# A change to a kernel

A Trainium2 kernel in Tile. Each change is traced through the code before it is run; then its result is given, and at the end why.

## The inputs

From the reference program:

~~~python
D_MODEL = 2048
BATCH = 1
SEQ = 256
DEPTH = 1
PLE_DIM = 256
D_CONV = D_MODEL // 2
CONV_K = 3
D_REC = D_MODEL // 2
HG_HEAD_DIM = 128
HG_HEADS = D_REC // HG_HEAD_DIM
HG_VDIM = D_REC // HG_HEADS
CHUNK = 64
EPS = 1e-6
LB_FLOOR = 1e-30
IN_SPLITS = [D_CONV, D_CONV, D_CONV, D_CONV,
             D_REC, D_REC, D_REC, D_REC,
             D_MODEL, D_MODEL]
IN_COLS = sum(IN_SPLITS)
kernel_name = "hybrid_shortconv_hgrn2_gated_merge"
_drawn_inputs = setup_inputs
def setup_inputs(seed: int = 0) -> dict:
    key = jax.random.key(seed)
    ks = jax.random.split(key, 16)
    f32 = jnp.float32
    nrm = lambda k, shp: jax.random.normal(k, shp, f32)
    return {
        "x": nrm(ks[0], (BATCH, SEQ, D_MODEL)),
        "p": nrm(ks[1], (DEPTH, BATCH, SEQ, PLE_DIM)),
        "norm_mix_g": 1.0 + 0.02 * nrm(ks[2], (DEPTH, D_MODEL)),
        "w_in": nrm(ks[3], (DEPTH, D_MODEL, IN_COLS)) * D_MODEL ** -0.5,
        "conv_w": nrm(ks[4], (DEPTH, CONV_K, D_CONV)) * CONV_K ** -0.5,
        "lb_param": 0.1 * nrm(ks[5], (DEPTH, D_REC)),
        "hg_norm_g": 1.0 + 0.02 * nrm(ks[6], (DEPTH, D_REC)),
        "w_a_out": nrm(ks[7], (DEPTH, D_CONV, D_MODEL)) * D_CONV ** -0.5,
        "w_b_out": nrm(ks[8], (DEPTH, D_REC, D_MODEL)) * D_REC ** -0.5,
        "w_o": nrm(ks[9], (DEPTH, D_MODEL, D_MODEL)) * D_MODEL ** -0.5,
        "ple_norm_g": 1.0 + 0.02 * nrm(ks[10], (DEPTH, D_MODEL)),
        "w_ple_gate": nrm(ks[11], (DEPTH, D_MODEL, D_MODEL)) * D_MODEL ** -0.5,
        "w_ple_proj": nrm(ks[12], (DEPTH, PLE_DIM, D_MODEL)) * PLE_DIM ** -0.5,
        "final_norm_g": 1.0 + 0.02 * nrm(ks[13], (D_MODEL,)),
    }
def setup_inputs(seed=0):
    import zlib
    import numpy as np
    out = dict(_drawn_inputs(seed))
    spreads = {}
    factors = {'norm_mix_g': 4.066,
     'hg_norm_g': 64.0,
     'ple_norm_g': 64.0,
     'final_norm_g': 7.689,
     'p': 8.0,
     'w_ple_gate': 8.0,
     'w_ple_proj': 8.0}
    for name, (base, spread) in spreads.items():
        noise = np.random.default_rng([zlib.crc32(name.encode()), seed]).standard_normal(out[name].shape)
        drawn = base * np.exp(spread * noise) if base else spread * noise
        out[name] = __import__('jax').numpy.asarray(drawn.astype(out[name].dtype))
    for name, factor in factors.items():
        out[name] = (out[name] * factor).astype(out[name].dtype)
    return out
~~~

## The kernel

This version passes the check below. Parts that the changes do not touch are left out, as marked.

~~~python
from contextlib import ExitStack
import numpy as np
import concourse.bass as bass
import concourse.tile as tile
from concourse import mybir
from concourse._compat import with_exitstack
F32 = mybir.dt.float32
F32R = mybir.dt.float32r
AF = mybir.ActivationFunctionType
ALU = mybir.AluOpType
PSUM = bass.MemoryType.PSUM
P = 128
T = 256
NT = T // P
D = 2048
KT = D // P
DC = 1024
DR = 1024
NH = 8
CW = 512
PLE = 256
EPS = 1e-6
WARM = 8
LB_FLOOR = 1e-30
LB_MAX = 1.0 - 1e-6
SCAN = 64
LEVELS = [32, 16, 8, 4]
NARROW, Q = len(LEVELS), 32
_FIELD = {"c": 0, "b": 2, "xa": 4, "za": 6, "q": 8, "f": 10, "iv": 12, "og": 14, "ga": 16, "gb": 20}
IN_ORDER = [(n, j) for j in range(2) for n in ("f", "q", "iv", "og", "c", "xa", "za", "b")]
IN_ORDER += [(n, j) for j in range(4) for n in ("ga", "gb")]
PRM_GMIX, PRM_GPLE, PRM_GHG, PRM_LB, PRM_CONV = 0, 16, 32, 40, 48
PRM_N = 72
PAD_CONST, PAD_SMALL = 8, 64
@with_exitstack
def hybrid_kernel(ctx, tc, xT, x, pT, prm, gfin, masks, w_in, w_a, w_b, w_o, w_pg, w_pp, out):
    nc = tc.nc
    const = ctx.enter_context(tc.tile_pool(name="const", bufs=1))
    wp = ctx.enter_context(tc.tile_pool(name="wp", bufs=1))
    small = ctx.enter_context(tc.tile_pool(name="small", bufs=1))
    ps = ctx.enter_context(tc.tile_pool(name="ps", bufs=1, space=PSUM))
    big = ctx.enter_context(tc.tile_pool(name="big", bufs=1))
    dram = ctx.enter_context(tc.tile_pool(name="dram", bufs=1, space=bass.MemoryType.DRAM))
    pools, closers = {}, {}
    def open_pool(name, side):
        closers[name] = ExitStack()
        pools[name] = closers[name].enter_context(
            tc.tile_pool(name=name, bufs=1, side=side, reuse_waits="tile")
        )
    def close_pool(name):
        closers.pop(name).close()
        del pools[name]
    open_pool("branch", "right")
    open_pool("tmp1", "right")
    state = {"tmp": "tmp1"}
    uid = [0]
    def nm(s):
        uid[0] += 1
        return f"{s}_{uid[0]}"
    def t4(tag="t4", bufs=None):
        bufs = bufs or {"tmp1": 8, "tmp2": 5, "tmp3": 5}[state["tmp"]]
        return pools[state["tmp"]].tile([P, 1024], F32, tag=tag, bufs=bufs, name=nm(tag))
    def bank(tag):
        return ps.tile([P, CW], F32, tag=tag, bufs=4, name=nm(tag))
    def sc(n, tag="sc", bufs=12):
        return small.tile([P, n], F32, tag=tag, bufs=bufs, name=nm(tag))
    stream = []
    loaded = {}
    parts = {}
    def raw_of(pos):
        q = pos // 2
        if q not in loaded:
            loaded[q] = wp.tile([P, 2, 2 * CW], F32, tag="raw", bufs=3, name=nm("raw"))
        return loaded[q]
    def load(pos):
        q = pos // 2
        if q not in loaded:
            raw = raw_of(pos)
            w, g, c = stream[2 * q]
            if q < APART // 2:
                for i in range(2):
                    w, g, c = stream[2 * q + i]
                    nc.sync.dma_start(out=raw[:, i, :], in_=w[g, :, c, :])
            else:
                nc.sync.dma_start(out=raw, in_=w[g, :, c : c + 2, :])
    def split(pos, halves=(0, 1)):
        load(pos)
        src = raw_of(pos)[:, pos % 2, :]
        pool, n = (pools["late"], 6) if pos >= gate and (pos - gate) % 10 >= 4 else (wp, 4)
        if pos not in parts:
            parts[pos] = tuple(
                pool.tile([P, 2 * CW], F32R, tag=tag, bufs=n, name=nm(tag)) for tag in ("whi", "wlo")
            )
        hi, lo = parts[pos]
        s = slice(halves[0] * CW, (halves[-1] + 1) * CW)
        a = nc.scalar.activation(out=hi[:, s], in_=src[:, s], func=AF.Copy)
        v = nc.vector.tensor_tensor(
            out=lo[:, s], in0=src[:, s], in1=hi[:, s].bitcast(F32), op=ALU.subtract
        )
        state["splits"] = (a.ins, v.ins)
    groups = [("PP", j, w_pp, j, "pT") for j in range(4)]
    for n, (kind, j) in enumerate(IN_ORDER):
        groups.append((kind, j, w_in, n, "hT"))
        if kind == "gb":
            groups.append(("A", j, w_a, j, "yaT"))
            groups.append(("B", j, w_b, j, "ybT"))
    groups += [("O", j, w_o, j, "mT") for j in range(4)]
    groups += [("PG", j, w_pg, j, "x1T") for j in range(4)]
    steps = []
    for gi, (kind, j, w, g, op) in enumerate(groups):
        for c in range(w.shape[2]):
            stream.append((w, g, c))
            steps.append((gi, c))
    last_group = len(steps) - w_pg.shape[2]
    gate = len(steps) - 4 * w_pg.shape[2]
    LEAD, AHEAD = 3, 4
    FIRST = 4
    TOKENS, NORM = FIRST + 6, FIRST + 10
    APART = 16
    prm_t = const.tile([P, PRM_N], F32, name="prm_t")
    praw = pools["tmp1"].tile([P, 1024], F32, tag="X", bufs=4, name="praw")[:, : 2 * T]
    pop = pools["tmp1"].tile([P, 1024], F32R, tag="X", bufs=4, name="pop")
    pop = pop.rearrange("p (w k t) -> p w k t", w=2, k=2)
    state["pT"] = (pop[:, 0], pop[:, 1])
    xraw = [t4() for _ in range(4)]
    def load_x(k, n):
        nc.sync.dma_start(
            out=xraw[k // 4].rearrange("p (k t) -> p k t", k=4)[:, k % 4 : k % 4 + n, :], in_=xT[:, k : k + n, :]
        )
    def load_half(pos, i, eng):
        w, g, c = stream[pos]
        s = slice(i * CW, (i + 1) * CW)
        eng.dma_start(out=raw_of(pos)[:, pos % 2, s], in_=w[g, :, c, s])
    load_half(0, 0, nc.scalar)
    for k in range(2):
        nc.sync.dma_start(out=praw[:, k * T : (k + 1) * T], in_=pT[:, k, :])
    load_half(0, 1, nc.scalar)
    for i in range(2):
        load_half(1, i, nc.sync)
    nc.sync.dma_start(out=prm_t, in_=prm)
    for c in (2, 3):
        for i in range(2):
            load_half(c, i, nc.sync)
    for c in (0, 1):
        for i in range(2):
            load_half(FIRST + c, i, nc.sync)
        load_x(2 * c, 2)
    load_x(4, 2)
    load_x(6, 2)
    if PAD_CONST:
        nc.gpsimd.memset(const.tile([P, PAD_CONST], F32, name="pad"), 0.0)
    if PAD_SMALL:
        nc.gpsimd.memset(small.tile([P, PAD_SMALL], F32, name="pad_small"), 0.0)
    mhalf = const.tile([P, 8], F32, name="mhalf")
    nc.gpsimd.memset(mhalf, -0.5)
    nc.scalar.activation(out=sc(8, "table", 1), in_=mhalf, func=AF.Exp)
    carry = const.tile([P, T], F32, name="carry")
    nc.gpsimd.memset(carry, 1.0)
    nc.gpsimd.memset(carry.rearrange("p (n c) -> p n c", c=SCAN)[:, :, 0:1], 0.0)
    near_m = const.tile([P, NARROW, Q], mybir.dt.int32, name="near_m")
    full_m = const.tile([P, 4, P], mybir.dt.int32, name="full_m")
    pw_d = dram.tile([P, 4, 2 * CW], F32, name="pw_d")
    def gain(base, k):
        return prm_t[:, base + k : base + k + 1]
    def operand(pool, tag, n):
        return tuple(pool.tile([P, n, T], F32R, tag=tag + x, bufs=1, name=nm(tag + x)) for x in "hl")
    def put(op, k, src, scale=None):
        hi, lo = op[0][:, k, :], op[1][:, k, :]
        if scale is None:
            nc.scalar.activation(out=hi, in_=src, func=AF.Copy)
            nc.vector.tensor_tensor(out=lo, in0=src, in1=hi.bitcast(F32), op=ALU.subtract)
        else:
            nc.scalar.activation(out=hi, in_=src, func=AF.Identity, scale=scale)
            nc.vector.scalar_tensor_tensor(
                out=lo, in0=src, scalar=scale, in1=hi.bitcast(F32), op0=ALU.mult, op1=ALU.subtract
            )
    def rsqrt_of(ss, n, width, tag):
        v = sc(n, tag + "v", 2)
        nc.vector.tensor_scalar(
            out=v, in0=ss, scalar1=1.0 / width, scalar2=EPS, op0=ALU.mult, op1=ALU.add
        )
        r = sc(n, tag + "r", 2)
        nc.gpsimd.tensor_tensor(out=r, in0=v, in1=mhalf[:, :n], op=ALU.pow)
        return r
    def blocks(ap):
        return ap.rearrange("p (c b e) -> p c b e", b=4, e=32)
    def spread(ap, t):
        return ap.rearrange("p (b c t e) -> p t c b e", b=4, c=4, t=NT)[:, t]
    def turned(src, lag, dst=None):
        d = dram.tile([P, 4, T], F32, tag="turn", bufs=3, name=nm("turn"))
        to = d.rearrange("(b i) a x -> a i b x", b=4)
        for a in range(4):
            nc.sync.dma_start(out=to[a], in_=src[32 * a : 32 * a + 32, :].rearrange("i (b x) -> i b x", b=4))
        yield
        nc.sync.dma_start(out=src, in_=d.rearrange("p a x -> p (a x)"))
        for _ in range(lag):
            yield
        dst = t4() if dst is None else dst
        nc.vector.transpose(
            out=dst.rearrange("p (k a e) -> p a k e", a=4, e=32), in_=src.rearrange("p (a k e) -> p a k e", a=4, e=32)
        )
        return dst
    def scaled(psum, dst, turn=False):
        for t in range(NT):
            nc.scalar.activation(
                out=spread(dst, t) if turn else dst[:, t * CW : (t + 1) * CW],
                in_=blocks(psum[t]) if turn else psum[t], func=AF.Identity,
                scale=state["rstd1"][:, t : t + 1],
            )
    def sig(psum, dst):
        for t in range(NT):
            nc.scalar.activation(
                out=dst[:, t * CW : (t + 1) * CW], in_=psum[t], func=AF.Sigmoid,
                scale=state["rstd1"][:, t : t + 1],
            )
    def times(psum, other, dst):
        for t in range(NT):
            s = slice(t * CW, (t + 1) * CW)
            nc.vector.scalar_tensor_tensor(
                out=dst[:, s], in0=psum[t], scalar=state["rstd1_2"][:, t : t + 1], in1=other[:, s],
                op0=ALU.mult, op1=ALU.mult,
            )
    def plain_times(psum, other, dst):
        for t in range(NT):
            nc.vector.tensor_tensor(
                out=spread(dst, t), in0=blocks(psum[t]), in1=blocks(other[:, t * CW : (t + 1) * CW]), op=ALU.mult
            )
    def segments(ap):
        return ap.rearrange("p (h k s c) -> p h k s c", h=4, k=2, c=SCAN)
# ... lines 230 to 238 left out
        one, low = (state[n][:, j * 4 : j * 4 + 4] for n in ("oml", "lbm"))
# ... lines 240 to 253 left out
        lf, last = t4(), sc(8, "lfl", 2)
# ... lines 255 to 279 left out
    def ep_q(j, psum):
        sg, qt = t4(), t4()
        sig(psum, sg)
        plain_times(psum, sg, qt)
        state["qT", j] = yield from turned(qt, 5, t4("qT", 1))
    def ep_iv(j, psum):
        v = t4("v", 1)
        scaled(psum, v)
        state["v", j] = v
        yield
    def ep_og(j, psum):
        sg, o = t4(), t4("og", 1)
        sig(psum, sg)
        times(psum, sg, o)
        state["og", j] = o
        yield
        yield from hgrn(j)
    def hgrn(j):
        kT, qT, b, tot, v, og = (state[n, j] for n in ("kT", "qT", "b", "tot", "v", "og"))
        tmp = pools["tmp1"]
        a = tmp.tile([P, 2, 4, P], F32, tag="a", bufs=1, name=nm("a"))
        nc.gpsimd.memset(a, 0.0)
        near = tmp.tile([P, 4, Q], F32, tag="near", bufs=1, name=nm("near"))
        aoff = tmp.tile([P, 4, P], F32, tag="aoff", bufs=1, name=nm("aoff"))
        def heads(ap):
            return ap.rearrange("p (h t) -> p h t", h=4)
        def halves(ap, B):
            r = ap.rearrange("p (n two h) -> p n two h", two=2, h=B // 2)
            return r[:, :, 0, :], r[:, :, 1, :]
        def tiles(ap, B):
            return ap.rearrange("p (h k n two c) -> p h k n two c", h=4, k=2, two=2, c=B // 2)
        def operands():
            return t4("X", 4).rearrange("p (w h t) -> p w h t", w=2, h=4)
# ... lines 313 to 329 left out
        def combine(e, B):
            X = operands()
            ev = tiles(e, B)
            xv = X.rearrange("p w h (n two c) -> p w h n two c", two=2, c=B // 2)
            for w, src in ((0, tiles(kT, B)), (1, tiles(qT, B))):
                for half in range(2):
                    blk = half if w == 0 else 1 - half
                    nc.vector.tensor_tensor(
                        out=xv[:, w, :, :, half, :], in0=ev[:, :, blk, :, half, :], in1=src[:, :, blk, :, half, :],
                        op=ALU.mult,
                    )
            return X
        def tile_product(out, X, h, n, i, m):
            s, t = (slice(z * n, (z + 1) * n) for z in (i, m))
            nc.tensor.matmul(out, X[:, 0, h, s], X[:, 1, h, t], start=True, stop=True, tile_position=(0, i * n))
        def keep(dst, mask, src):
            nc.vector.copy_predicated(out=dst, mask=mask, data=src)
        def everywhere(ap):
            return ap.rearrange("p h (o c) -> p h o c", o=1).to_broadcast([P, 4, 4, Q])
        def onto(blk, mask, src):
            m = full_m[:, mask : mask + 1, :].to_broadcast([P, 4, P])
            keep(
                a[:, blk].rearrange("p h (o c) -> p h o c", c=Q), m.rearrange("p h (o c) -> p h o c", c=Q),
                everywhere(src),
            )
# ... lines 355 to 361 left out
        for B in LEVELS:
# ... lines 363 to 494 left out
    def ep_c(j, psum):
        c = t4()
        for t in range(NT):
            nc.scalar.activation(
                out=c[:, t * CW : (t + 1) * CW], in_=psum[t], func=AF.Identity,
                scale=state["rstd1_2"][:, t : t + 1],
            )
        state["c", j] = c
        yield
# ... lines 504 to 513 left out
                def w(tap):
                    c = PRM_CONV + tap * 8 + k
                    return prm_t[:, c : c + 1]
# ... lines 517 to 532 left out
    def ep_za(j, psum):
        sg, zs = t4(), t4()
        sig(psum, sg)
        times(psum, sg, zs)
        state["zs", j] = zs
        yield
    def ep_b(j, psum):
        bz = t4()
        plain_times(psum, state["zs", j], bz)
        ya = yield from turned(bz, 4)
        nc.vector.tensor_tensor(out=ya, in0=state["cv", j], in1=ya, op=ALU.mult)
        yield
        hi, lo = (x[:, j * 4 : (j + 1) * 4, :].rearrange("p k t -> p (k t)") for x in state["yaT"])
        nc.scalar.activation(out=hi, in_=ya, func=AF.Copy)
        nc.vector.tensor_tensor(out=lo, in0=ya, in1=hi.bitcast(F32), op=ALU.subtract)
    def ep_ga(j, psum):
        g = t4("ga", 2)
        sig(psum, g)
        state["ga", j] = g
        yield
    def ep_gb(j, psum):
        g = t4("gb", 2)
        sig(psum, g)
        state["gb", j] = g
        yield
    def ep_a(j, psum):
        g = state["ga", j]
        for t in range(NT):
            s = slice(t * CW, (t + 1) * CW)
            nc.vector.tensor_tensor(out=g[:, s], in0=g[:, s], in1=psum[t], op=ALU.mult)
        yield
    def ep_bb(j, psum):
        ga, gb = state["ga", j], state["gb", j]
        for t in range(NT):
            s = slice(t * CW, (t + 1) * CW)
            nc.vector.tensor_tensor(out=gb[:, s], in0=gb[:, s], in1=psum[t], op=ALU.mult)
        m = t4()
        for t in range(NT):
            s = slice(t * CW, (t + 1) * CW)
            nc.gpsimd.tensor_tensor(out=spread(m, t), in0=blocks(ga[:, s]), in1=blocks(gb[:, s]), op=ALU.add)
        m = yield from turned(m, 3)
        k = j * 4
        hi, lo = (x[:, k : k + 4, :].rearrange("p k t -> p (k t)") for x in state["mT"])
        nc.scalar.activation(out=hi, in_=m, func=AF.Copy)
        nc.vector.tensor_tensor(out=lo, in0=m, in1=hi.bitcast(F32), op=ALU.subtract)
    def ep_o(j, psum):
        xs = state["x"]
        src = t4()
        for t in range(NT):
            d = xs[:, t, j * CW : (j + 1) * CW]
            nc.vector.tensor_tensor(out=d, in0=d, in1=psum[t], op=ALU.add)
            nc.scalar.activation(
                out=src[:, t * CW : (t + 1) * CW], in_=d, func=AF.Square,
                accum_out=state["ss2"][:, t * 4 + j : t * 4 + j + 1],
            )
        x1 = src
        for t in range(NT):
            nc.scalar.activation(
                out=spread(x1, t), in_=blocks(xs[:, t, j * CW : (j + 1) * CW]), func=AF.Copy
            )
        x1 = yield from turned(x1, 3)
        for c in range(4):
            put(state["x1T"], j * 4 + c, x1[:, c * T : (c + 1) * T], gain(PRM_GPLE, j * 4 + c))
        if j == 3:
            tot = sc(2, "tot2", 1)
            nc.vector.tensor_reduce(
                out=tot, in_=state["ss2"].rearrange("p (t j) -> p t j", t=NT),
                axis=mybir.AxisListType.X, op=ALU.add,
            )
            state["rstd2"] = rsqrt_of(tot, NT, D, "r2")
    def ep_pp(j, psum):
        pw = t4()
        a = nc.scalar.activation(out=pw[:, :CW], in_=psum[0], func=AF.Copy)
        v = nc.vector.tensor_copy(out=pw[:, CW:], in_=psum[1])
        state["copied"] = (a.ins, v.ins)
        yield
        yield
        nc.sync.dma_start(out=pw_d[:, j, :], in_=pw)
    def load_pw(j):
        state["pw", j] = t4("pw", 2)
        nc.sync.dma_start(out=state["pw", j], in_=pw_d[:, j, :])
    def ep_pg(j, psum):
        xs, pw, gt = state["x"], state["pw", j], t4()
        junk = t4()
# ... lines 617 to 645 left out
    def last_norm(t):
# ... lines 647 to 652 left out
        for q in (2, 0, 3, 1):
            s = slice(q * CW, (q + 1) * CW)
            d = xs[:, t, s]
            if q < 2:
                nc.scalar.activation(out=d, in_=d, func=AF.Identity, scale=r)
            elif q == 2:
                nc.vector.tensor_scalar(out=d, in0=d, scalar1=r, scalar2=None, op0=ALU.mult)
            else:
                nc.vector.scalar_tensor_tensor(
                    out=d, in0=d, scalar=r, in1=state["gfin"][:, s], op0=ALU.mult, op1=ALU.mult
                )
            (nc.scalar if q == 1 else nc.sync).dma_start(out=out[:, t, s], in_=d)
    def ep_last(t, halves):
        for h, psum in enumerate(halves):
            last_half(t, h, psum)
        last_norm(t)
        yield
    epilogues = {
        "f": ep_f, "q": ep_q, "iv": ep_iv, "og": ep_og, "c": ep_c, "xa": ep_xa, "za": ep_za, "b": ep_b,
        "ga": ep_ga, "gb": ep_gb, "A": ep_a, "B": ep_bb, "O": ep_o, "PG": ep_pg, "PP": ep_pp,
    }
    state["hT"] = operand(big, "x", KT)
    warm = pools["tmp1"].tile([P, 4, P], F32, tag="aoff", bufs=1, name="warm")
    nc.vector.memset(warm, 0.0)
    warm = warm.rearrange("p h t -> p (h t)").bitcast(mybir.dt.bfloat16)[:, :CW]
    wb = bank("s")
    for _ in range(WARM):
        nc.tensor.matmul(wb, warm[:, :P], warm, start=True, stop=True)
    def put_x(k):
        put(state["hT"], k, xraw[k // 4][:, (k % 4) * T : (k % 4 + 1) * T], gain(PRM_GMIX, k))
    xtok = []
    def load_tokens(q):
        if q == 0:
            state["ss1"] = sc(2 * NT, "ss1", 1)
        xtok.append(t4())
        nc.sync.dma_start(out=xtok[q], in_=x[:, q // 2, (q % 2) * 1024 : (q % 2 + 1) * 1024])
    def add_squares(q):
        tc.keep_in_program_order(nc.scalar.activation(
            out=xtok[q], in_=xtok[q], func=AF.Square, accum_out=state["ss1"][:, q : q + 1]
        ))
    def norm_of_x():
        tot = sc(NT, "tot1", 1)
        nc.vector.tensor_reduce(
            out=tot, in_=state["ss1"].rearrange("p (t h) -> p t h", t=NT),
            axis=mybir.AxisListType.X, op=ALU.add,
        )
        r = state["rstd1"] = rsqrt_of(tot, NT, D, "r1")
        state["rstd1_2"] = sc(NT, "r1s", 1)
        nc.vector.tensor_tensor(out=state["rstd1_2"], in0=r, in1=r, op=ALU.mult)
    def begin():
# ... lines 703 to 707 left out
        nc.vector.tensor_tensor(out=sm, in0=ex, in1=rc, op=ALU.mult)
        nc.vector.tensor_tensor(out=lba, in0=sm, in1=sm, op=ALU.subtract)
        lbc, lbm, oml = (sc(NH, f"lc{i}", 1) for i in range(3))
        nc.vector.tensor_scalar(
            out=lbc, in0=lba, scalar1=0.0, scalar2=LB_MAX, op0=ALU.max, op1=ALU.min
        )
        nc.vector.tensor_scalar(out=lbm, in0=lbc, scalar1=LB_FLOOR, scalar2=None, op0=ALU.max)
        nc.vector.tensor_scalar(
            out=oml, in0=lbc, scalar1=-1.0, scalar2=1.0, op0=ALU.mult, op1=ALU.add
        )
        state["lbm"], state["oml"] = lbm, oml
    def second_part():
        close_pool("tmp1")
        open_pool("m", "left")
        open_pool("tmp2", "right")
        state["tmp"] = "tmp2"
        state["mT"] = operand(pools["m"], "m", KT)
    def residual(j):
        for t in range(NT):
            s = slice(j * CW, (j + 1) * CW)
            nc.sync.dma_start(out=state["x"][:, t, s], in_=x[:, t, s])
    def load_gfin():
        g = state["gfin"] = pools["tmp3"].tile([P, D], F32, name="gfin_t")
        nc.sync.dma_start(out=g, in_=gfin.partition_broadcast(P))
    def put_p(k):
        put(state["pT"], k, praw[:, k * T : (k + 1) * T])
    def third_part():
        close_pool("tmp2")
        close_pool("branch")
        open_pool("tmp3", "right")
        state["tmp"] = "tmp3"
        xs = pools["tmp3"].tile([P, NT, D], F32, name="xs")
        state["x"] = xs
        residual(0)
        state["ss2"] = sc(8, "ss2", 1)
        state["ss3"] = sc(12, "ss3", 1)
        nc.gpsimd.memset(state["ss3"].rearrange("p (t j) -> p t j", t=NT)[:, :, 5:6], EPS)
    def step(e):
        a, v = state["splits"]
        with tc.issue_after(a), tc.issue_after(v):
            try:
                next(e)
            except StopIteration:
                active.remove(e)
    def advance():
        for e in list(active):
            step(e)
    def finish():
        while active:
            advance()
    def ahead(pos):
        return LEAD + min(max(pos - gate, 0) // 4, 5)
    def product(psum, op, k, t, hi, lo, first, last):
        oh, ol = (x[:, k, t * P : (t + 1) * P] for x in op)
        nc.tensor.matmul(psum, oh, hi, start=first, stop=False)
        nc.tensor.matmul(psum, oh, lo, start=False, stop=False)
        nc.tensor.matmul(psum, ol, hi, start=False, stop=last)
    active = []
    psum = None
    done = 0
    for pos, (gi, c) in enumerate(steps[:last_group]):
        kind, j, w, g, opname = groups[gi]
        nch = w.shape[2]
        if pos == gate:
            close_pool("m")
            open_pool("late", "left")
        while done < min(pos + 1 + ahead(pos), len(steps)):
            if done < 2:
                for i in range(2):
                    if done == 0:
                        put_p(i)
                    split(done, (i,))
            else:
                with ExitStack() as behind:
                    for i in state["copied"] if done >= FIRST else ():
                        behind.enter_context(tc.issue_after(i))
                    for k in range(2 * (done - FIRST), min(2 * (done - FIRST) + 2, KT)) if done >= FIRST else ():
                        put_x(k)
                    split(done)
            done += 1
        if pos == 0:
            load(FIRST + 2)
            for k in (8, 10):
                load_x(k, 2)
# ... lines 792 to 794 left out
        if pos >= gate and c == 0:
            load_pw(j)
        if pos == FIRST + 4:
            begin()
        if 0 <= pos - NORM < 4:
# ... lines 800 to 802 left out
        if pos == NORM + 4:
            active.append(ep_f(0, waiting))
            step(active[-1])
            nc.gpsimd.memset(full_m, 0)
            for i in range(4):
                z = slice(i * Q, (i + 1) * Q)
                nc.sync.dma_start(out=near_m[z], in_=masks[z, :NARROW, z])
                nc.sync.dma_start(out=full_m[z, :, z], in_=masks[z, NARROW:, z])
        if c == 0:
            psum = [bank("s" if kind == "PP" and j >= 2 else "g") for _ in range(NT)]
        hi, lo = parts.pop(pos)
        for i in range(2):
            k = 2 * c + i
            s = slice(i * CW, (i + 1) * CW)
            for t in range(NT):
                product(psum[t], state[opname], k, t, hi[:, s], lo[:, s], k == 0, k == 2 * nch - 1)
        for q in range(done, min(done + AHEAD, len(steps)) if pos >= FIRST else 0):
            load(q)
        if 0 <= pos - TOKENS < 4:
            load_tokens(pos - TOKENS)
        advance()
        if kind == "O" and j == 0 and c == nch - 3:
            finish()
            third_part()
        if kind == "O" and j > 0 and c == 1:
            residual(j)
        if kind == "O" and j == 2 and c == 4:
            load_gfin()
        if c == nch - 1:
            if kind == "f" and j == 0:
                waiting = psum
                for n in ("yaT", "ybT"):
                    state[n] = operand(pools["branch"], n, DC // P)
            if kind == "ga" and j == 0:
                finish()
                second_part()
            if kind == "O" and j == 0:
                state["x1T"] = operand(big, "x", KT)
            if kind == "f" and j == 0:
                continue
            active.append(epilogues[kind](j, psum))
            step(active[-1])
    load_pw(3)
    nlast = len(steps) - last_group
    for t, halves in ((0, (0, 1)), (1, (0,)), (1, (1,))):
        bk, n = bank("g"), CW // 2
        for c in range(nlast):
            if done < len(steps):
                split(done)
                done += 1
            hi, lo = parts[last_group + c]
            for i in range(2):
                k = 2 * c + i
                s = slice(i * CW + halves[0] * n, i * CW + (halves[-1] + 1) * n)
                product(bk[:, : len(halves) * n], state["x1T"], k, t, hi[:, s], lo[:, s], k == 0, k == KT - 1)
            if c % 2:
                advance()
        if t == 0:
            active.append(ep_last(t, [bk[:, h * n : (h + 1) * n] for h in halves]))
        else:
            last_half(t, halves[0], bk[:, :n])
    last_norm(1)
    finish()
    close_pool("tmp3")
    close_pool("late")
def _chunks(w):
    k, n = w.shape
    v = w.reshape(k // 256, 2, P, n // CW, CW)
    return np.ascontiguousarray(v.transpose(3, 2, 0, 1, 4)).reshape(n // CW, P, k // 256, 2 * CW)
def _features(v):
    return v.reshape(-1, P).T
def _level_masks():
    s, t = np.meshgrid(np.arange(P), np.arange(P), indexing="ij")
    levels = [(s // B == t // B) & (s % B // (B // 2) != t % B // (B // 2)) for B in LEVELS]
    rest = s // 2 == t // 2
    m = levels + [(s < t) & ~rest, (s > t) & ~rest, (s <= t) & rest, (s >= t) & rest]
    return np.ascontiguousarray(np.stack(m, 1).astype(np.int32))
def _in_order(v):
    return np.concatenate([v[:P], v[: P - 1 : -1]], 0)
def kernel(**inputs):
# ... lines 883 to 913 left out
    args = [
        nc.dram_tensor(f"in_{n}", v.shape, mybir.dt.from_np(v.dtype), kind="ExternalInput").ap()
        for n, v in arrays.items()
    ]
    out = nc.dram_tensor("out_0", (P, NT, D), F32, kind="ExternalOutput").ap()
# ... lines 919 to 924 left out
~~~

## The check

Each version is built for the chip and then run in the instruction-level simulator with its race detector on. The run must end, and the outputs must be finite and agree with the reference within bounds. A version can fail by a data race, a semaphore race, a deadlock, NaN or inf, wrong values, a read of memory that it has not written, or a refusal by the build. The simulator fills memory that was never written with NaN and refuses most reads of bytes that still belong to an earlier tile. Tile gives a tile its slot at its first write; tiles of one tag take their slots in the order in which the code first writes them, while other ready work may be reordered; a deadlock over slots is found when the kernel is built. The race detector takes semaphore waits and drains, with what follows from them, as order. Queue order serves between TensorE's matmuls and transposes, except in the row-tile case below; on another engine it does not order a compute instruction's write after an earlier compute instruction's read, whatever the distance. It also counts as data races, when nothing orders them, two engines on one PSUM bank and 32-partition quadrant, reads included; two matmuls from different row tiles of one tiling mode into one bank and quadrant; and two Pool instructions in which different Q7 cores both read or both write the same 16 partitions, the cores being counted from each operand's start partition. A wait on an engine's compute instruction covers its earlier compute instructions. Most reads of SBUF or PSUM bytes last written under another tensor's name are refused, padding included.

## Change 1, to the kernel above

~~~diff
--- before.py
+++ after.py
@@ -25,6 +25,7 @@
 LB_MAX = 1.0 - 1e-6
 SCAN = 64
 LEVELS = [32, 16, 8, 4]
+SEVEN = [(6,), (0, 2, 4, 6), (0, 2, 4, 6), (0, 2, 4, 6)]
 NARROW, Q = len(LEVELS), 32
 _FIELD = {"c": 0, "b": 2, "xa": 4, "za": 6, "q": 8, "f": 10, "iv": 12, "og": 14, "ga": 16, "gb": 20}
 IN_ORDER = [(n, j) for j in range(2) for n in ("f", "q", "iv", "og", "c", "xa", "za", "b")]
@@ -58,46 +59,15 @@
         uid[0] += 1
         return f"{s}_{uid[0]}"
     def t4(tag="t4", bufs=None):
-        bufs = bufs or {"tmp1": 8, "tmp2": 5, "tmp3": 5}[state["tmp"]]
+        bufs = bufs or {"tmp1": 8, "tmp2": 3, "tmp3": 5}[state["tmp"]]
         return pools[state["tmp"]].tile([P, 1024], F32, tag=tag, bufs=bufs, name=nm(tag))
     def bank(tag):
         return ps.tile([P, CW], F32, tag=tag, bufs=4, name=nm(tag))
     def sc(n, tag="sc", bufs=12):
         return small.tile([P, n], F32, tag=tag, bufs=bufs, name=nm(tag))
-    stream = []
     loaded = {}
     parts = {}
-    def raw_of(pos):
-        q = pos // 2
-        if q not in loaded:
-            loaded[q] = wp.tile([P, 2, 2 * CW], F32, tag="raw", bufs=3, name=nm("raw"))
-        return loaded[q]
-    def load(pos):
-        q = pos // 2
-        if q not in loaded:
-            raw = raw_of(pos)
-            w, g, c = stream[2 * q]
-            if q < APART // 2:
-                for i in range(2):
-                    w, g, c = stream[2 * q + i]
-                    nc.sync.dma_start(out=raw[:, i, :], in_=w[g, :, c, :])
-            else:
-                nc.sync.dma_start(out=raw, in_=w[g, :, c : c + 2, :])
-    def split(pos, halves=(0, 1)):
-        load(pos)
-        src = raw_of(pos)[:, pos % 2, :]
-        pool, n = (pools["late"], 6) if pos >= gate and (pos - gate) % 10 >= 4 else (wp, 4)
-        if pos not in parts:
-            parts[pos] = tuple(
-                pool.tile([P, 2 * CW], F32R, tag=tag, bufs=n, name=nm(tag)) for tag in ("whi", "wlo")
-            )
-        hi, lo = parts[pos]
-        s = slice(halves[0] * CW, (halves[-1] + 1) * CW)
-        a = nc.scalar.activation(out=hi[:, s], in_=src[:, s], func=AF.Copy)
-        v = nc.vector.tensor_tensor(
-            out=lo[:, s], in0=src[:, s], in1=hi[:, s].bitcast(F32), op=ALU.subtract
-        )
-        state["splits"] = (a.ins, v.ins)
+    sums = {}
     groups = [("PP", j, w_pp, j, "pT") for j in range(4)]
     for n, (kind, j) in enumerate(IN_ORDER):
         groups.append((kind, j, w_in, n, "hT"))
@@ -106,13 +76,78 @@
             groups.append(("B", j, w_b, j, "ybT"))
     groups += [("O", j, w_o, j, "mT") for j in range(4)]
     groups += [("PG", j, w_pg, j, "x1T") for j in range(4)]
-    steps = []
+    items = []
     for gi, (kind, j, w, g, op) in enumerate(groups):
+        if kind == "gb":
+            continue
         for c in range(w.shape[2]):
-            stream.append((w, g, c))
-            steps.append((gi, c))
-    last_group = len(steps) - w_pg.shape[2]
-    gate = len(steps) - 4 * w_pg.shape[2]
+            it = {"gi": gi, "kind": kind, "j": j, "c": c, "last": c == w.shape[2] - 1}
+            if kind != "ga":
+                key = ("PP", j // 2) if kind == "PP" else (gi, c // 2)
+                items.append(dict(it, w=(w, g, c), raw=key, slot=len(items) % 2))
+            elif c in SEVEN[j]:
+                items.append(dict(it, kind="S", w=(w, g, c), raw=(gi, c)))
+            else:
+                for n in range(2):
+                    items.append(
+                        dict(it, kind="C", n=n, w=(w, g + n, c), raw=(gi, c), slot=n, last=it["last"] and n == 1)
+                    )
+    def raw_of(pos):
+        it = items[pos]
+        if it["raw"] not in loaded:
+            if it["kind"] == "S":
+                t = pools["st"].tile([P, 2, 2 * CW], F32, tag="sraw", bufs=2, name=nm("sraw"))
+            else:
+                t = wp.tile([P, 2, 2 * CW], F32, tag="raw", bufs=3, name=nm("raw"))
+            loaded[it["raw"]] = t
+        return loaded[it["raw"]]
+    def load(pos):
+        it = items[pos]
+        if it["raw"] not in loaded:
+            raw, (w, g, c) = raw_of(pos), it["w"]
+            if it["kind"] in ("S", "C"):
+                for n in range(2):
+                    nc.sync.dma_start(out=raw[:, n, :], in_=w[g + n, :, c, :])
+            elif pos < APART:
+                for i in range(2):
+                    w, g, c = items[pos + i]["w"]
+                    nc.sync.dma_start(out=raw[:, i, :], in_=w[g, :, c, :])
+            else:
+                nc.sync.dma_start(out=raw, in_=w[g, :, c : c + 2, :])
+    def pair_of(pool, n, tags=("whi", "wlo"), width=2 * CW):
+        return tuple(pool.tile([P, width], F32R, tag=tag, bufs=n, name=nm(tag)) for tag in tags)
+    def cut(hi, lo, src):
+        a = nc.scalar.activation(out=hi, in_=src, func=AF.Copy)
+        v = nc.vector.tensor_tensor(out=lo, in0=src, in1=hi.bitcast(F32), op=ALU.subtract)
+        state["splits"] = (a.ins, v.ins)
+    def split(pos, halves=(0, 1)):
+        it = items[pos]
+        load(pos)
+        src = raw_of(pos)[:, it.get("slot", 0), :]
+        if pos not in parts:
+            spare = pos >= gate and (pos - gate) % 10 >= 4
+            parts[pos] = pair_of(pools["late"], 6) if spare else pair_of(wp, 4)
+        hi, lo = parts[pos]
+        s = slice(halves[0] * CW, (halves[-1] + 1) * CW)
+        cut(hi[:, s], lo[:, s], src[:, s])
+    def combine_weights(pos):
+        st = pools["st"]
+        raw = raw_of(pos).rearrange("p n (k c) -> p (n k) c", k=2)
+        b22 = pair_of(st, 1, ("bhi", "blo"), CW)
+        cut(b22[0], b22[1], raw[:, 3, :])
+        nc.vector.tensor_tensor(out=raw[:, 0::2], in0=raw[:, 2:4], in1=raw[:, 0::2], op=ALU.subtract)
+        nc.vector.tensor_tensor(out=raw[:, 3], in0=raw[:, 3], in1=raw[:, 0], op=ALU.subtract)
+        nc.vector.tensor_tensor(out=raw[:, 1], in0=raw[:, 1], in1=raw[:, 3], op=ALU.subtract)
+        ts = []
+        for i in range(2):
+            hi, lo = pair_of(st, 3, ("thi", "tlo"))
+            cut(*(v.rearrange("p (n c) -> p n c", n=2) for v in (hi, lo)), raw[:, i::2])
+            ts += [(hi[:, n * CW : (n + 1) * CW], lo[:, n * CW : (n + 1) * CW]) for n in range(2)]
+        sums[pos] = (b22, *ts)
+    last_group = len(items) - w_pg.shape[2]
+    gate = len(items) - 4 * w_pg.shape[2]
+    parked = next(n for n, it in enumerate(items) if it["kind"] == "A" and it["j"] == 3)
+    begun = next(n for n, it in enumerate(items) if it["kind"] == "C" and it["c"] == 3 and it["n"] == 1)
     LEAD, AHEAD = 3, 4
     FIRST = 4
     TOKENS, NORM = FIRST + 6, FIRST + 10
@@ -128,7 +163,7 @@
             out=xraw[k // 4].rearrange("p (k t) -> p k t", k=4)[:, k % 4 : k % 4 + n, :], in_=xT[:, k : k + n, :]
         )
     def load_half(pos, i, eng):
-        w, g, c = stream[pos]
+        w, g, c = items[pos]["w"]
         s = slice(i * CW, (i + 1) * CW)
         eng.dma_start(out=raw_of(pos)[:, pos % 2, s], in_=w[g, :, c, s])
     load_half(0, 0, nc.scalar)
@@ -186,19 +221,24 @@
         return ap.rearrange("p (c b e) -> p c b e", b=4, e=32)
     def spread(ap, t):
         return ap.rearrange("p (b c t e) -> p t c b e", b=4, c=4, t=NT)[:, t]
-    def turned(src, lag, dst=None):
-        d = dram.tile([P, 4, T], F32, tag="turn", bufs=3, name=nm("turn"))
+    def to_dram(src, tag, bufs):
+        d = dram.tile([P, 4, T], F32, tag=tag, bufs=bufs, name=nm(tag))
         to = d.rearrange("(b i) a x -> a i b x", b=4)
         for a in range(4):
             nc.sync.dma_start(out=to[a], in_=src[32 * a : 32 * a + 32, :].rearrange("i (b x) -> i b x", b=4))
+        return d
+    def square_turn(dst, src):
+        nc.vector.transpose(
+            out=dst.rearrange("p (k a e) -> p a k e", a=4, e=32), in_=src.rearrange("p (a k e) -> p a k e", a=4, e=32)
+        )
+    def turned(src, lag, dst=None):
+        d = to_dram(src, "turn", 3)
         yield
         nc.sync.dma_start(out=src, in_=d.rearrange("p a x -> p (a x)"))
         for _ in range(lag):
             yield
         dst = t4() if dst is None else dst
-        nc.vector.transpose(
-            out=dst.rearrange("p (k a e) -> p a k e", a=4, e=32), in_=src.rearrange("p (a k e) -> p a k e", a=4, e=32)
-        )
+        square_turn(dst, src)
         return dst
     def scaled(psum, dst, turn=False):
         for t in range(NT):
@@ -545,36 +585,94 @@
         hi, lo = (x[:, j * 4 : (j + 1) * 4, :].rearrange("p k t -> p (k t)") for x in state["yaT"])
         nc.scalar.activation(out=hi, in_=ya, func=AF.Copy)
         nc.vector.tensor_tensor(out=lo, in0=ya, in1=hi.bitcast(F32), op=ALU.subtract)
-    def ep_ga(j, psum):
-        g = t4("ga", 2)
-        sig(psum, g)
-        state["ga", j] = g
-        yield
-    def ep_gb(j, psum):
-        g = t4("gb", 2)
-        sig(psum, g)
-        state["gb", j] = g
-        yield
+    def add(out, a, b):
+        nc.vector.tensor_tensor(out=out, in0=a, in1=b, op=ALU.add)
+    def quarters(j):
+        return [state[n][:, t * CW : (t + 1) * CW] for n in ("ga", "gb") for t in range(NT)]
+    def ep_products(j, bk):
+        for n in ("ga", "gb"):
+            state[n] = t4(n, 1)
+        a0, a1, b0, b1 = quarters(j)
+        add(a0, bk["P1"], bk["P6"])
+        add(b0, a0, bk["P5"])
+        add(a1, a0, bk["P7"])
+        add(b1, a1, bk["P5"])
+    def ep_gates(j, n, bk):
+        q = quarters(j)
+        add(q[2 * n], bk["P1"] if n == 0 else q[2], bk["c", n, 0])
+        add(q[2 * n + 1], q[2 * n + 1], bk["c", n, 1])
+        for t in range(NT):
+            d = q[2 * n + t]
+            nc.scalar.activation(out=d, in_=d, func=AF.Sigmoid, scale=state["rstd1"][:, t : t + 1])
+    def token_sums():
+        nu = len(SEVEN[1])
+        state["S"] = pair_of(pools["st"], 1, ("shi", "slo"), nu * 4 * P)
+        state["S"] = tuple(v.rearrange("p (u s t) -> p u s t", u=nu, s=4) for v in state["S"])
+        for half in (1, 0):
+            F, S = t4(), t4()
+            hi, lo = (
+                v[:, 8 * half : 8 * half + 8, :].rearrange("p (u r) t -> p u r t", r=4)[:, :, :2] for v in state["hT"]
+            )
+            nc.vector.tensor_tensor(
+                out=F.rearrange("p (u r t) -> p u r t", u=2, r=2), in0=hi.bitcast(F32), in1=lo.bitcast(F32), op=ALU.add
+            )
+            yield
+            Fv = F.rearrange("p (u r b t) -> p u r b t", u=2, r=2, b=2)
+            Sv = S.rearrange("p (u s t) -> p u s t", u=2, s=4)
+            a11, a12, a21, a22 = Fv[:, :, 0, 0], Fv[:, :, 1, 0], Fv[:, :, 0, 1], Fv[:, :, 1, 1]
+            s1, s2, s3, s4 = (Sv[:, :, i] for i in range(4))
+            for out, u, v, op in (
+                (s1, a21, a22, ALU.add), (s2, s1, a11, ALU.subtract),
+                (s3, a11, a21, ALU.subtract), (s4, a12, s2, ALU.subtract),
+            ):
+                nc.vector.tensor_tensor(out=out, in0=u, in1=v, op=op)
+            hi, lo = (v[:, 2 * half : 2 * half + 2] for v in state["S"])
+            nc.scalar.activation(out=hi, in_=Sv, func=AF.Copy)
+            nc.vector.tensor_tensor(out=lo, in0=Sv, in1=hi.bitcast(F32), op=ALU.subtract)
+            yield
     def ep_a(j, psum):
-        g = state["ga", j]
+        g = state["ga"]
         for t in range(NT):
             s = slice(t * CW, (t + 1) * CW)
             nc.vector.tensor_tensor(out=g[:, s], in0=g[:, s], in1=psum[t], op=ALU.mult)
         yield
+    def put_m(j, m):
+        hi, lo = (x[:, 4 * j : 4 * j + 4, :].rearrange("p k t -> p (k t)") for x in state["mT"])
+        nc.scalar.activation(out=hi, in_=m, func=AF.Copy)
+        nc.vector.tensor_tensor(out=lo, in0=m, in1=hi.bitcast(F32), op=ALU.subtract)
     def ep_bb(j, psum):
-        ga, gb = state["ga", j], state["gb", j]
+        ga, gb = state["ga"], state["gb"]
         for t in range(NT):
             s = slice(t * CW, (t + 1) * CW)
             nc.vector.tensor_tensor(out=gb[:, s], in0=gb[:, s], in1=psum[t], op=ALU.mult)
         m = t4()
         for t in range(NT):
             s = slice(t * CW, (t + 1) * CW)
-            nc.gpsimd.tensor_tensor(out=spread(m, t), in0=blocks(ga[:, s]), in1=blocks(gb[:, s]), op=ALU.add)
-        m = yield from turned(m, 3)
-        k = j * 4
-        hi, lo = (x[:, k : k + 4, :].rearrange("p k t -> p (k t)") for x in state["mT"])
-        nc.scalar.activation(out=hi, in_=m, func=AF.Copy)
-        nc.vector.tensor_tensor(out=lo, in0=m, in1=hi.bitcast(F32), op=ALU.subtract)
+            nc.vector.tensor_tensor(out=spread(m, t), in0=blocks(ga[:, s]), in1=blocks(gb[:, s]), op=ALU.add)
+        if j == 3:
+            m = yield from turned(m, 3)
+            put_m(j, m)
+        else:
+            state["m", j] = to_dram(m, f"m{j}", 1)
+            yield
+    def unpark():
+        srcs = []
+        for j in range(3):
+            if j == 0:
+                srcs = [t4() for _ in range(2)]
+                for i in range(2):
+                    nc.sync.dma_start(out=srcs[i], in_=state["m", i].rearrange("p a x -> p (a x)"))
+                yield
+                yield
+            if j == 2:
+                srcs.append(t4())
+                nc.sync.dma_start(out=srcs[2], in_=state["m", 2].rearrange("p a x -> p (a x)"))
+                yield
+                yield
+            m = t4()
+            square_turn(m, srcs[j])
+            put_m(j, m)
+            yield
     def ep_o(j, psum):
         xs = state["x"]
         src = t4()
@@ -669,7 +767,7 @@
         yield
     epilogues = {
         "f": ep_f, "q": ep_q, "iv": ep_iv, "og": ep_og, "c": ep_c, "xa": ep_xa, "za": ep_za, "b": ep_b,
-        "ga": ep_ga, "gb": ep_gb, "A": ep_a, "B": ep_bb, "O": ep_o, "PG": ep_pg, "PP": ep_pp,
+        "A": ep_a, "B": ep_bb, "O": ep_o, "PG": ep_pg, "PP": ep_pp,
     }
     state["hT"] = operand(big, "x", KT)
     warm = pools["tmp1"].tile([P, 4, P], F32, tag="aoff", bufs=1, name="warm")
@@ -718,10 +816,9 @@
         state["lbm"], state["oml"] = lbm, oml
     def second_part():
         close_pool("tmp1")
-        open_pool("m", "left")
+        open_pool("st", "left")
         open_pool("tmp2", "right")
         state["tmp"] = "tmp2"
-        state["mT"] = operand(pools["m"], "m", KT)
     def residual(j):
         for t in range(NT):
             s = slice(j * CW, (j + 1) * CW)
@@ -757,21 +854,78 @@
             advance()
     def ahead(pos):
         return LEAD + min(max(pos - gate, 0) // 4, 5)
-    def product(psum, op, k, t, hi, lo, first, last):
-        oh, ol = (x[:, k, t * P : (t + 1) * P] for x in op)
+    def triple(psum, op, part, first, last):
+        (oh, ol), (hi, lo) = op, part
         nc.tensor.matmul(psum, oh, hi, start=first, stop=False)
         nc.tensor.matmul(psum, oh, lo, start=False, stop=False)
         nc.tensor.matmul(psum, ol, hi, start=False, stop=last)
+    def product(psum, op, k, t, hi, lo, first, last):
+        triple(psum, tuple(x[:, k, t * P : (t + 1) * P] for x in op), (hi, lo), first, last)
+    used, left = {}, {}
+    def count_products(j):
+        order = [it for it in items if it["kind"] in ("S", "C") and it["j"] == j]
+        used.clear()
+        left.clear()
+        for it in order:
+            for name in names_of(it):
+                left[name] = left.get(name, 0) + 1
+    def names_of(it):
+        if it["kind"] == "C":
+            return [("c", it["n"], t) for i in range(2) for t in range(NT)]
+        return ["P1", ("c", 0, 0), ("c", 1, 0), "P5", "P7", "P6", ("c", 0, 1)]
+    def into(name, op, part):
+        left[name] -= 1
+        triple(banks[name], op, part, name not in used, left[name] == 0)
+        used[name] = True
+    def unit_products(pos):
+        it = items[pos]
+        c, h = it["c"], state["hT"]
+        def x_of(r, t):
+            return tuple(v[:, 2 * c + r, t * P : (t + 1) * P] for v in h)
+        hi, lo = parts.pop(pos)
+        halves = [(hi[:, i * CW : (i + 1) * CW], lo[:, i * CW : (i + 1) * CW]) for i in range(2)]
+        names = names_of(it)
+        if it["kind"] == "C":
+            for n, name in enumerate(names):
+                into(name, x_of(n // 2, n % 2), halves[n // 2])
+            return
+        b22, t1, t3, t4_, t2 = sums.pop(pos)
+        s1, s2, s3, s4 = (tuple(v[:, SEVEN[1].index(c), i] for v in state["S"]) for i in range(4))
+        for name, op, part in zip(names, (x_of(0, 0), x_of(1, 0), s4, s1, s3, s2, x_of(1, 1)),
+                                  (halves[0], halves[1], b22, t1, t3, t2, t4_)):
+            into(name, op, part)
+    def pinned(start):
+        traced = nc.cur_bb.bb.instructions
+        for engine in (i.engine for i in state["splits"]):
+            chain = [i for i in traced[max(start - 400, 0) :] if i.engine == engine]
+            fresh = {i.name for i in traced[start:]}
+            for a, b in zip(chain, chain[1:]):
+                if b.name in fresh:
+                    tc.add_manual_dep(
+                        b, a.name,
+                        mybir.DependencyInfo(mybir.DependencyClass.NoSync, mybir.DependencyReason.DATA),
+                        reason="order",
+                    )
     active = []
+    banks = {}
     psum = None
     done = 0
-    for pos, (gi, c) in enumerate(steps[:last_group]):
-        kind, j, w, g, opname = groups[gi]
+    for pos, it in enumerate(items[:last_group]):
+        mark = len(nc.cur_bb.bb.instructions)
+        kind, j, c, last = (it[n] for n in ("kind", "j", "c", "last"))
+        _, _, w, g, opname = groups[it["gi"]]
         nch = w.shape[2]
         if pos == gate:
             close_pool("m")
             open_pool("late", "left")
-        while done < min(pos + 1 + ahead(pos), len(steps)):
+        if pos == parked:
+            close_pool("st")
+            open_pool("m", "left")
+            state["mT"] = operand(pools["m"], "m", KT)
+            active.append(unpark())
+        if pos + 2 < len(items) and items[pos + 2]["kind"] == "S":
+            combine_weights(pos + 2)
+        while done < min(pos + 1 + ahead(pos), len(items)):
             if done < 2:
                 for i in range(2):
                     if done == 0:
@@ -808,19 +962,38 @@
                 z = slice(i * Q, (i + 1) * Q)
                 nc.sync.dma_start(out=near_m[z], in_=masks[z, :NARROW, z])
                 nc.sync.dma_start(out=full_m[z, :, z], in_=masks[z, NARROW:, z])
-        if c == 0:
-            psum = [bank("s" if kind == "PP" and j >= 2 else "g") for _ in range(NT)]
-        hi, lo = parts.pop(pos)
-        for i in range(2):
-            k = 2 * c + i
-            s = slice(i * CW, (i + 1) * CW)
-            for t in range(NT):
-                product(psum[t], state[opname], k, t, hi[:, s], lo[:, s], k == 0, k == 2 * nch - 1)
-        for q in range(done, min(done + AHEAD, len(steps)) if pos >= FIRST else 0):
+        if kind in ("S", "C"):
+            if c == 0 and it.get("n", 0) == 0:
+                count_products(j)
+                for name, tag in zip(("P6", ("c", 0, 1), "P5", "P7", "P1", ("c", 0, 0), ("c", 1, 0), ("c", 1, 1)), "ggggssss"):
+                    banks[name] = bank(tag)
+            if kind == "C" and c == nch - 1 and it["n"] == 0:
+                ep_products(j, banks)
+            unit_products(pos)
+            if kind == "C" and c == nch - 1:
+                ep_gates(j, it["n"], banks)
+        else:
+            if c == 0:
+                psum = [bank("s" if kind == "PP" and j >= 2 else "g") for _ in range(NT)]
+            hi, lo = parts.pop(pos)
+            for i in range(2):
+                k = 2 * c + i
+                s = slice(i * CW, (i + 1) * CW)
+                for t in range(NT):
+                    product(psum[t], state[opname], k, t, hi[:, s], lo[:, s], k == 0, k == 2 * nch - 1)
+        for q in range(done, min(done + AHEAD, len(items)) if pos >= FIRST else 0):
+            if items[q]["kind"] == "S" and "st" not in pools:
+                break
             load(q)
         if 0 <= pos - TOKENS < 4:
             load_tokens(pos - TOKENS)
         advance()
+        if kind == "S":
+            advance()
+        if pos == begun:
+            finish()
+            second_part()
+            active.append(token_sums())
         if kind == "O" and j == 0 and c == nch - 3:
             finish()
             third_part()
@@ -828,26 +1001,24 @@
             residual(j)
         if kind == "O" and j == 2 and c == 4:
             load_gfin()
-        if c == nch - 1:
+        if last and kind not in ("S", "C"):
             if kind == "f" and j == 0:
                 waiting = psum
                 for n in ("yaT", "ybT"):
                     state[n] = operand(pools["branch"], n, DC // P)
-            if kind == "ga" and j == 0:
-                finish()
-                second_part()
             if kind == "O" and j == 0:
                 state["x1T"] = operand(big, "x", KT)
-            if kind == "f" and j == 0:
-                continue
-            active.append(epilogues[kind](j, psum))
-            step(active[-1])
+            if not (kind == "f" and j == 0):
+                active.append(epilogues[kind](j, psum))
+                step(active[-1])
+        if begun < pos < parked + 8:
+            pinned(mark)
     load_pw(3)
-    nlast = len(steps) - last_group
+    nlast = len(items) - last_group
     for t, halves in ((0, (0, 1)), (1, (0,)), (1, (1,))):
         bk, n = bank("g"), CW // 2
         for c in range(nlast):
-            if done < len(steps):
+            if done < len(items):
                 split(done)
                 done += 1
             hi, lo = parts[last_group + c]
~~~

### Trace

1. Hunks in order.
 - `SEVEN` names the chunk pairs that use a seven-product scheme. tmp2's `t4` goes from 5 to 3 slots.
 - `stream` and `steps` become `items`, with fields `raw` and `slot`. `gb` is folded into the `ga` items, as "S" or "C".
 - `raw_of`, `load` and `split` use these fields. S items have `sraw` (2 slots) in pool `st`. `combine_weights` makes `bhi/blo` and `thi/tlo`.
 - `turned` is cut into `to_dram` and `square_turn`.
 - `ep_ga` and `ep_gb` become `ep_products` and `ep_gates`. `token_sums`, `put_m` and `unpark` are new, with DRAM tags m0, m1 and m2.
 - `second_part` opens `st` instead of `m`; `m` opens at `parked`.
 - New product helpers use all 8 PSUM banks (4 "g", 4 "s"). `pinned` adds order edges. The main loop is rewritten.

2. Algebra of the weights. Flattened raw is 0=B11, 1=B21, 2=B12, 3=B22, with n as the column block and k as the row half. `raw[:, 0::2] = raw[:, 2:4] - raw[:, 0::2]` gives T1=B12-B11 in 0 and T3=B22-B12 in 2; each element is read no later than it is overwritten. Then 3 = B22-T1 = T2, and 1 = B21-T2 = -T4. The `ts` order is T1, T3, -T4, T2, which matches `b22, t1, t3, t4_, t2`. `b22` is cut before raw 3 is changed. This closes.

3. Algebra of the tokens. s1=A21+A22, s2=s1-A11, s3=A11-A21, s4=A12-s2. In the quarters, a0=P1+P6, b0=a0+P5, a1=a0+P7 and b1=a1+P5. Then c00 takes A12·B21, c10 takes s4·B22, and c01 takes A22·(-T4). ga t=0 is P1+c00, ga t=1 is U3-P4, gb t=0 is U4+P3, and gb t=1 is U3+P5 plus c11. These are the Winograd outputs.

4. Does `split` of an S item see raw before `combine_weights` alters it? At the start of iteration pos, `done` is pos+3, so item pos+2 is already split when `combine_weights(pos + 2)` runs. It reads slot 0 through `it.get("slot", 0)`, which is B11 and B21, as `halves` needs. Closed.

5. Pool `st` before its first use. PP gives 4 items and the 16 groups of 8 give 128, so ga0 starts at 132. c=0..5 are C items 132 to 143, c=6 is S item 144, and c=7 gives 145 and 146. `begun` is c=3, n=1, item 139. At 139 the load loop covers 143 to 146 and breaks at 144 because `st` is not open. At 140 it is open and 144 loads. The split of 144 comes in iteration 141 and its combine in 142. `token_sums` joins at 139. It writes half 1 (u=2,3) at advances 140 and 141, before item 144 reads index 3. Closed.

6. PSUM counts. For j=0, `left[("c",0,0)]` is 7·2+1=15 and P1 is 1. The first product of each name starts a group and the last one stops it. Eight names take eight separate banks, so no group clears another's bits. `hgrn(1)` may still want "s" banks while c00, c10 and c11 hold three. Its bank uses are in omitted lines, so this stays a modest deadlock risk.

7. Does `slot=len(items) % 2` agree with where `load` puts each chunk? For ordinary items, `load` runs `nc.sync.dma_start(out=raw, in_=w[g, :, c : c + 2, :])` when the first item of the pair is met. That puts even c in raw[:, 0] and odd c in raw[:, 1]. `split` reads `raw_of(pos)[:, it.get("slot", 0), :]`. In the early items every group starts at an even index: 4, 12, up to 124. There slot equals c % 2, and for PP it equals j % 2.

8. After ga0. It contributes 7·2+1=15 items, so A0 starts at len(items)=147. `len(items)` is evaluated before the append, so A0 c=0 has slot 1, c=1 slot 0, c=2 slot 1 and c=3 slot 0. The loads are c=0,1 and then c=2,3. Item 147 therefore splits chunk 1, while the loop multiplies it with k=2c+i=0,1, which are the features of chunk 0. Item 148 does the reverse.

9. Could a later count undo it? B0 starts at 151, odd. ga1 starts at 155 and adds 4 S and 8 C, 12 items, so A1 starts at 167, odd. ga2 and ga3 add 12 each and the A/B pairs 8 each, so the parity stays odd. O and PG also start odd, with 8 chunks each. Every A, B, O and PG product has adjacent 256-row weight chunks exchanged. The C items use `slot=n` and are unaffected. `load_half` uses pos % 2 only below item 6. No printed line permutes the activations of yaT, ybT, mT or x1T to match. All the bytes are written and finite, so no NaN follows; the values are wrong.

10. Operand legality. `add(a0, bk["P1"], bk["P6"])`, and in `ep_gates` the add of `bk["P1"]` and `bk["c", 0, 0]`, are VectorE `tensor_tensor` with both inputs in PSUM. The Trainium skill's PSUM page says a VectorE instruction may take at most one tensor input from PSUM, and that the second is read as zeros with no error. That is a second source of wrong values on the chip. The Trainium skill does not say whether the builder refuses it, so a refusal remains possible.

11. tmp2 slots. `unpark` holds src0, src1 and m0, which is 3; m0 is freed by `put_m`. It needs seven advances with no other `t4` user, since B3's epilogue starts after 8 items. `token_sums` needs F and S twice, and each pair is freed by its last reader. In `ep_bb`, for j < 3, m is free once `to_dram` has read it. No cycle appears.

12. Lifetimes of `st` and `m`. `close_pool("st")` comes at A3, after the last S item has popped its sums. `m` opens then, and mT is filled by `unpark` and by `ep_bb(3)`, ahead of the matching O chunks in traced order. The Pool add in `ep_bb` moved to Vector, with legal SBUF operands.

13. Weighing. The exchanged chunks occur on every schedule and spoil all gated merges, the O projection and the PLE gate by far more than rounding. The two-PSUM-input adds may be refused at build, and the omitted `hgrn` bank use leaves a small deadlock chance; both would come first if real, but neither is shown. The forecast is a run that ends with finite but wrong outputs.

Verdict before the run: it gives wrong values (chance of passing: 3 in 100).

### Result

The version was refused by the build.

~~~text
AssertionError: tensor_tensor: in0 and in1 cannot both be in PSUM; an instruction reads at most one non-scalar input from PSUM (copy one to SBUF first)
  line 1091, in kernel: hybrid_kernel(tc, *args, out)
  line 971, in hybrid_kernel: ep_products(j, banks)
  line 596, in ep_products: add(a0, bk["P1"], bk["P6"])
  line 589, in add: nc.vector.tensor_tensor(out=out, in0=a, in1=b, op=ALU.add)
~~~

## Trying a fix

Step 10 found it: in0 `bk["P1"]` and in1 `bk["P6"]` at line 596 are both PSUM, and `ep_gates` repeats the slip with `bk["c", 0, 0]`. P1 must pass through SBUF. The exchanged `slot` of steps 7 to 9 holds too and is mended alongside.

~~~diff
--- before.py
+++ after.py
@@ -85,5 +85,5 @@
             if kind != "ga":
                 key = ("PP", j // 2) if kind == "PP" else (gi, c // 2)
-                items.append(dict(it, w=(w, g, c), raw=key, slot=len(items) % 2))
+                items.append(dict(it, w=(w, g, c), raw=key, slot=(j if kind == "PP" else c) % 2))
             elif c in SEVEN[j]:
                 items.append(dict(it, kind="S", w=(w, g, c), raw=(gi, c)))
@@ -594,11 +594,13 @@
             state[n] = t4(n, 1)
         a0, a1, b0, b1 = quarters(j)
-        add(a0, bk["P1"], bk["P6"])
+        nc.vector.tensor_copy(out=a0, in_=bk["P1"])
+        add(a0, a0, bk["P6"])
         add(b0, a0, bk["P5"])
         add(a1, a0, bk["P7"])
         add(b1, a1, bk["P5"])
+        nc.vector.tensor_copy(out=a0, in_=bk["P1"])
     def ep_gates(j, n, bk):
         q = quarters(j)
-        add(q[2 * n], bk["P1"] if n == 0 else q[2], bk["c", n, 0])
+        add(q[2 * n], q[2 * n], bk["c", n, 0])
         add(q[2 * n + 1], q[2 * n + 1], bk["c", n, 1])
         for t in range(NT):
~~~

Every add now has one PSUM input. `a0` carries P1 into P1+P6 and, once its readers are traced, P1 again for `ep_gates`; no tile or bank is added. The new slot equals the half that `load` fills, also after the odd 15 items of ga0. The remaining risk is what the refusal hid: a deadlock over the eight banks with `hgrn`, the three `t4` slots of tmp2, or the edges of `pinned`. Chance of passing: 77 in 100.

The patched version passed the check.

The run confirms that the patched version builds and passes; it was not run on a chip. The operand hunks cure the refusal at both printed places, keep the seven products and add two VectorE copies each time `ep_products` runs. "P1 must pass through SBUF" is too strong: copying the other bank of each pair would also do. No run tested the `slot` hunk alone, so its need rests on the recount.

## Why change 1 failed

The deciding rule is the limit of one tensor input from PSUM for a VectorE instruction. The Trainium skill's PSUM page states it, and the builder enforces it as it traces the line, so no program existed to give a value.

Before the change, the gate epilogues `ep_ga` and `ep_gb` put each bank through `sig`, a ScalarE activation with one tensor input, so neither gave a VectorE instruction two PSUM inputs.

The trace in hindsight. Step 13 went wrong in ranking. Step 10 found the operand pair and the limit, then treated it as a source of wrong values and its refusal as unshown. A build refusal precedes every simulated value, so it had to rank above them.

Steps 7 to 9 hold on recount: A0 starts at 147, B0 at 151, ga1 at 155 and A1 at 167, all odd, so `slot=len(items) % 2` swaps the chunks of each pair in A, B, O and PG. No run showed this second fault: the failing version stopped at the build, and the patched version takes the slot from `c`, or from `j` for PP.

Step 3's sums agree with the patched lines, and the deadlock chance of step 6 did not appear in the patched version.

To carry over. When a change combines matmul results with each other instead of evacuating each one, check for every VectorE instruction which memory each tensor input is in, pointer scalars aside. At most one may be in PSUM; the build refuses a `tensor_tensor` with two, and that refusal ranks ahead of any value fault found elsewhere.
